# A change to a kernel

A Trainium2 kernel in raw Bass. Each change is traced through the code before it is run; then its result is given, and at the end why.

## The inputs

From the reference program:

~~~python
D_MODEL = 2048
BATCH = 1
SEQ = 256
DEPTH = 1
MIX_WIDTH = D_MODEL
MLA_WIDTH = D_MODEL // 2
HGRN_WIDTH = MIX_WIDTH - MLA_WIDTH
MLA_HEADS = 8
MLA_V_DIM = MLA_WIDTH // MLA_HEADS
MLA_NOPE_DIM = 128
MLA_ROPE_DIM = 64
MLA_Q_RANK = D_MODEL // 4
MLA_KV_RANK = D_MODEL // 8
ROPE_BASE = 10000.0
Q_BLOCK = 128
HGRN_HEADS = 8
HGRN_KEY_DIM = 128
HGRN_VAL_DIM = HGRN_WIDTH // HGRN_HEADS
HGRN_QK_WIDTH = HGRN_HEADS * HGRN_KEY_DIM
HGRN_CHUNK = 64
D_FF = 4 * D_MODEL
NORM_EPS = 1e-6
N_MOD = 6
IN_WIDTH = MLA_Q_RANK + MLA_KV_RANK + MLA_ROPE_DIM + 3 * HGRN_QK_WIDTH + 2 * HGRN_WIDTH
GRID_W = 64
WIN_R = 8
WIN_C = 16
ATTN_HEADS = 8
HEAD_DIM = 128
D_ATTN = ATTN_HEADS * HEAD_DIM
D_CONV = D_MODEL // 2
CONV_WIDTH = 31
CONV_PAD = CONV_WIDTH // 2
D_FF_2 = -(-8 * D_MODEL // (3 * 256)) * 256
EPS = 1e-6
IN_SPLITS = [D_ATTN, D_ATTN, D_ATTN, D_CONV, D_CONV, D_MODEL, D_MODEL]
N_IN = sum(IN_SPLITS)
_drawn_inputs = setup_inputs
def setup_inputs(seed=0):
    out = dict(first_inputs(seed))
    for name, value in second_inputs(seed + 1).items():
        if name != "x":
            out[name + "_2"] = value
    return out
def setup_inputs(seed=0):
    import zlib
    import numpy as np
    out = dict(_drawn_inputs(seed))
    spreads = {}
    factors = {'post_mix_g': 2.77,
     'pre_mlp_g': 2.831,
     'post_mlp_g': 2.819,
     'q_norm_g': 8.0,
     'kv_norm_g': 5.683,
     'hgrn_norm_g': 12.739,
     'hgrn_lb_logits_fwd': 3.093,
     'hgrn_lb_logits_bwd': 3.414,
     'rpb_2': 2.677,
     'conv_ln_b_2': 3.74,
     'b_dw_2': 2.782}
    for name, (base, spread) in spreads.items():
        noise = np.random.default_rng([zlib.crc32(name.encode()), seed]).standard_normal(out[name].shape)
        drawn = base * np.exp(spread * noise) if base else spread * noise
        out[name] = __import__('jax').numpy.asarray(drawn.astype(out[name].dtype))
    for name, factor in factors.items():
        out[name] = (out[name] * factor).astype(out[name].dtype)
    return out
~~~

## The kernel

This version passes the check below. Parts that the changes do not touch are left out, as marked.

~~~python
from contextlib import ExitStack
import numpy as np
import concourse.bass as bass
from concourse import mybir
F32 = mybir.dt.float32
F32R = mybir.dt.float32r
I32 = mybir.dt.int32
U8 = mybir.dt.uint8
ALU = mybir.AluOpType
ACT = mybir.ActivationFunctionType
AX = mybir.AxisListType
P = 128
# ... lines 13 to 19 left out
NW = 512
SLOTS = 4
MW = 1024
PAIRS = 2, 2, 2, 1, 1
BLOCKS = len(PAIRS)
FIRST_PAIR = [sum(PAIRS[:b]) for b in range(BLOCKS)]
WIDTH = [2 * P * n for n in PAIRS]
PIECE_ROWS = [4 // n for n in PAIRS]
PIECES = [DT // r for r in PIECE_ROWS]
PIECE_OF = [(b, p) for b in range(BLOCKS) for p in range(PIECES[b])]
FIRST_PIECE = [sum(PIECES[:b]) for b in range(BLOCKS)]
SHIFT_OPS = [sum(PIECE_ROWS[b] for b, _ in PIECE_OF[:n]) for n in range(len(PIECE_OF) + 1)]
OPENING_GROUPS = 2 * DT // 8
MOD_SLOTS = 4
UNBROKEN = "w_oa", "in_v"
# ... lines 35 to 88 left out
        later, earlier = blocks[:, 1].ravel()[None], blocks[:, 0].ravel()[None]
# ... lines 90 to 120 left out
def sides(pieces, chunks):
    return [(j, *piece) for j, piece in zip(chunks, pieces, strict=True)]
def plan_sides(phases):
    pieces = 0
    for ph in phases:
        ph.piece0 = pieces
        assert ph.iters == 1 or len(ph.side) % MOD_SLOTS == 0
        pieces += len(ph.side) * ph.iters
def plan(phases, uses):
    chunks, uses, panels, extras, halves = 0, list(uses), 0, 0, 0
    last = [None] * SLOTS
    for ph in phases:
        ph.chunk0, ph.use0, ph.panel0, ph.extra0, ph.half0 = chunks, list(uses), panels, extras, halves
        ph.last_before = list(last)
        for s in range(SLOTS):
            uses[s] += ph.slot_uses[s] * ph.iters
        ph.n_extra = sum(EXTRA[lin.kind] for lin, _, _ in ph.body)
# ... lines 138 to 144 left out
    return phases
def build(nc, d, out):
    ctx = ExitStack()
    with ctx:
# ... lines 149 to 195 left out
        ps = ctx.enter_context(nc.psum_tensor("ps", [P, 8, 512], F32))
# ... lines 197 to 288 left out
        in_v = lin(d["w_in_2"][0], acts, col0=2 * HEADS * P, width=NW, step=NW, kind="tokens_raw",
# ... lines 290 to 298 left out
        phases = plan([
            Phase("in_s", 1, [(in_q, 0, 0), (in_kv, 0, 0), (l_v, 0, 0)], outer=True),
            Phase("in_v", 1, [(l_v, 1, 0)], sides(gate_a[0:9], (0, 0, 1, 1, *range(2, 7)))),
# ... lines 302 to 314 left out
            Phase("in_v2", 1, [(in_v, i, 0) for i in range(2)]),
# ... lines 316 to 322 left out
        plan_sides(phases)
        by_name = {ph.name: ph for ph in phases}
# ... lines 325 to 327 left out
        lo_ready = sem("lo_ready")
        chunk_used = sem("chunk_used")
        half_ready = sem("half_ready")
        summed = sem("summed")
        scale_used, shift_used, gains_ready = sem("scale_used"), sem("shift_used"), sem("gains_ready")
# ... lines 333 to 358 left out
        def pieces_at(ph, j):
            return [(n, *piece) for n, (at_chunk, *piece) in enumerate(ph.side) if at_chunk == j]
# ... lines 361 to 363 left out
        def opening_slot(n, section):
            slot = 2 * (n % 2) + 1 - section
            return (mod_more, slot, more_landed[slot]) if n % 4 >= 2 else (mod_w, slot, mod_landed[slot])
# ... lines 367 to 370 left out
        def token_bank(ph, b):
            if ph.name == "in_s":
                return 2 * b
            return 6 if ph.name == "in_v" else 2 * bank_pair(ph, b)
# ... lines 375 to 475 left out
        o_2 = Tokens(y_2, row_2, partial=True, row_landed=row_2_landed)
        t_3 = Turn(y_2, column("mix_pre_g_2", 0, DT))
        att2 = Attention(None, v2_tok, prob2, prob2_t, heads_2, NA_SCALE, bias, lag=2)
        s_conv = Split(zc, HEADS, acts[:, HEADS:2 * HEADS])
        s_merged = Split(gate2, DT, acts)
        o_3 = Tokens(y_3, row_3, row_landed=row_3_landed)
        t_4 = Turn(y_3, column("ffn_pre_g_2", 0, DT))
        o_4 = Tokens(y_4, row_4, row_landed=row_4_landed, stream=False)
        last_of = {"w_or": o_1, "down_1": o_2, "out_2": o_3, "down_2": o_4}
        by_tokens = {"w_oa": o_1, "w_or": o_1, "down_0": o_2, "down_1": o_2, "out_2": o_3, "down_2": o_4}
        ADDED = (0, 0), (1, 0), (0, 1), (1, 1), (0, 2), (1, 2), (0, 3), (1, 3)
        def weighed(o, half, b):
            cut = slice(b * NW, (b + 1) * NW)
            if o is o_1:
                return xh_1[:, half, cut]
            if o.partial and b == D // NW - 1:
                return o.row[:, half * NW:(half + 1) * NW]
            return o.y[:, half, cut]
        def weighed_at(o, b, half):
            ph = by_name["out_2"]
            if b < D // NW - 1:
                return (summed, panel_seq(ph, 0, b) + 1) if half == 0 else o.weighed(b + 1)
            return o.weighed(4) if half == 0 else (summed, summed_all("out_2"))
        def added_at(o, half, quarter):
            return o.added(ADDED.index((half, quarter)) + 1 if o.stream else 4 * half + quarter + 1)
        dve_chain = sem("dve_chain")
        loads = sem("loads")
        const_set, cols_turned, cols_moved, x_parked = map(
            sem, ("const_set", "cols_turned", "cols_moved", "x_parked"))
        x_loads = sem("x_loads")
        late_loads = sem("late_loads")
        c_sig, c_silu = map(sem, ("c_sig", "c_silu"))
        lb_diff, lb_sig, f_sig, lb_done, f_done, k_done, ksum_done, q_done = map(
            sem, ("lb_diff", "lb_sig", "f_sig", "lb_done", "f_done", "k_done", "ksum_done", "q_done"))
        diag_mm, diag_moved = map(sem, ("diag_mm", "diag_moved"))
        ho_stat, ln_stat = Count(sem("ho_stat")), Count(sem("ln_stat"))
        level_mm, level_selected, level_updated, level_placed, off_mm, off_moved = map(
            sem, ("level_mm", "level_selected", "level_updated", "level_placed", "off_mm", "off_moved"))
        ho_mm, ho_moved, ho_sq, ho_sum, hg_sig, hg_gate, h_out, h_hi, h_lo = map(
            sem, ("ho_mm", "ho_moved", "ho_sq", "ho_sum", "hg_sig", "hg_gate", "h_out", "h_hi", "h_lo"))
        lat_squared, lat_stat, lat_scaled, lat_turned, lat_hi, lat_lo, kr_moved, kr_doubled = map(
            sem, ("lat_squared", "lat_stat", "lat_scaled", "lat_turned", "lat_hi", "lat_lo", "kr_moved", "kr_doubled"))
        pos_landed, angles, sines, rot_mm, rot_done = map(
            sem, ("pos_landed", "angles", "sines", "rot_mm", "rot_done"))
        bias_landed, bias_done, cb_sig, z_done, conv_step = map(
            sem, ("bias_landed", "bias_done", "cb_sig", "z_done", "conv_step"))
        ln_fold, ln_mm, ln_mean, ln_center, ln_sq, ln_norm, ln_sig, gates_sig = map(
            sem, ("ln_fold", "ln_mm", "ln_mean", "ln_center", "ln_sq", "ln_norm", "ln_sig",
                  "gates_sig"))
        gate_ready, out_stored = map(sem, ("gate_ready", "out_stored"))
        bias_rows, raw_rows = (t[:].rearrange("p s h i c -> p (s h i c)").rearrange("p (g n c) -> p g n c", n=8, c=GRID_W)
                               for t in (bias, bias_raw))
        block = ctx.enter_context(nc.Block())
        @block.sync
        def _(sp):
            def load_x():
                for half in range(2):
                    sp.dma_start(x_tok[:, half, :], d["x"][0, half * P:(half + 1) * P, :]).then_inc(x_loads, 16)
            def opening_piece(block, p, section):
                n = FIRST_PIECE[block] + p
                tile, slot, arrived = opening_slot(n, section)
                if n >= 4:
                    if section:
                        sp.wait_ge(scale_used, n - 3)
                    else:
                        sp.wait_ge(shift_used, SHIFT_OPS[n - 3])
                col, r = section * D + 2 * P * FIRST_PAIR[block], PIECE_ROWS[block]
                sp.dma_start(tile[:, slot, :].rearrange("p (k n) -> p k n", k=r),
                             w_mod[p * r * P:(p + 1) * r * P, col:col + WIDTH[block]]
                             .rearrange("(k p) n -> p k n", p=P)
                             ).then_inc(arrived, 16)
            def chunk(ph, it, j, first):
                b, k0, kn = ph.chunks[j]
                lin_, p0, stride = ph.body[b]
                free = freed(ph, it, j, first)
                if free is not None:
                    sp.wait_ge(lo_ready, free)
                row = (lin_.row_tile + k0) * P
                panel = p0 + it * stride
                src = lin_.w[row:row + kn * P, bass.ds(panel * lin_.step + lin_.col0, lin_.width)]
# ... lines 556 to 568 stand in the diff
            for n, (block, p) in enumerate(PIECE_OF):
                opening_piece(block, p, 1)
                opening_piece(block, p, 0)
                if n == 0:
                    load_x()
# ... lines 574 to 580 stand in the diff
                        load_x()
                if ph.iters > 1:
                    with sp.Fori(1, ph.iters) as it:
                        for j in range(ph.n_chunks):
                            chunk(ph, it, j, False)
                            for piece in pieces_at(ph, j):
                                side(ph, it, *piece)
            for g in range(8):
                half, quarter = divmod(g, 4)
                cut = slice(quarter * NW, (quarter + 1) * NW)
                sp.wait_ge(*o_4.added(g + 1))
                sp.dma_start(out[0, half * P:(half + 1) * P, cut], y_4[:, half, cut]).then_inc(out_stored, 16)
            sp.wait_ge(out_stored, 8 * 16)
        @block.gpsimd
        def _(pool):
            pool.dma_start(masks_i[:, :], d["masks"]).then_inc(late_loads, 16)
            for dst, src in vector_loads(d, v_rows, early=False):
                pool.dma_start(dst, src).then_inc(late_loads, 16)
            pool.dma_start(pos_i[:, :], d["positions"][0:1, :].to_broadcast([P, T])).then_inc(pos_landed, 16)
            ph = phases[0]
            for j in range(ph.n_chunks):
                b, k0, kn = ph.chunks[j]
                lin_, p0, _ = ph.body[b]
                if j == 0:
                    pool.wait_ge(shift_used, FIRST_CHUNK)
                if j >= SLOTS:
                    pool.wait_ge(lo_ready, j - SLOTS + 1)
                pool.dma_start(wide[0][:, j % SLOTS, 0:kn, 0:lin_.width],
                               lin_.w[k0 * P:(k0 + kn) * P,
                                      p0 * lin_.step + lin_.col0:p0 * lin_.step + lin_.col0 + lin_.width]
                               .rearrange("(k p) n -> p k n", p=P)).then_inc(first_landed[j % SLOTS], 16)
            tile, c0 = t_2.shift
            pool.wait_ge(mods_done, 10)
            pool.wait_ge(*o_1.power(8))
            for k in range(DT):
                if k >= 4:
                    pool.wait_ge(*t_2.lo(k - 3))
                pool.wait_ge(*t_2.hi(k + 1))
                pool.tensor_scalar(ring[:, k % 4, :], acts[:, k, 0, :].bitcast(F32), tile[:, c0 + k:c0 + k + 1], None,
                                   ALU.subtract).then_inc(t_2.ring.sem, 1)
            pool.wait_ge(gate_ready, 2)
            pool.dma_start(gate_row[0, :].rearrange("(k p) -> p k", p=P), gate_col[:, :],
                           allow_slow_non_contiguous=True).then_inc(gate_stored, 16)
            pool.wait_ge(gate_stored, 16)
            pool.dma_start(row_2[:, :], gate_row[0:1, :].to_broadcast([P, D])).then_inc(row_2_landed, 16)
            pool.wait_ge(summed, summed_all("down_1"))
            pool.wait_ge(*t_3.turned(DT))
            for r in range(GRID_ROWS):
                for i in range(GRID_ROWS):
                    src = bass.AP(d["rpb_2"].tensor,
                                  (i - r + WIN_R - 1) * RPB_W + WIN_C - 1 - (GRID_W - 1),
                                  [[1, GRID_W], [RPB_H * RPB_W, HEADS], [1, GRID_W]])
                    rows = slice((r % 2) * GRID_W, (r % 2 + 1) * GRID_W)
                    pair = r * GRID_ROWS + i
                    pool.wait_ge(chunk_used, chunk_seq(by_name["in_c"], pair // 4, 2 * (pair % 4)) + 1)
                    pool.dma_start(bias_raw[rows, r // 2, :, i, :], src).then_inc(bias_landed, 16)
            pool.wait_ge(ln_norm, 2 * HEADS)
            pool.dma_start(row_3[:, :], d["mix_post_g_2"][0:1, :].to_broadcast([P, D])).then_inc(row_3_landed, 16)
            pool.wait_ge(extra, extra_all("gate_up"))
            pool.dma_start(row_4[:, :], d["ffn_post_g_2"][0:1, :].to_broadcast([P, D])).then_inc(row_4_landed, 16)
        @block.tensor
        def _(pe):
            def panel(ph, it, b, first):
                lin_ = ph.body[b][0]
                seq, pair = panel_seq(ph, it, b), bank_pair(ph, b)
                if not (first and ph.panel0 + b < 2):
                    pe.wait_ge(summed, seq - 1)
                ids = chunk_ids(ph, b)
                for j in ids:
                    _, k0, kn = ph.chunks[j]
                    slot = j % SLOTS
                    pe.wait_ge(lo_ready, chunk_seq(ph, it, j) + 1)
                    if first and b == 0 and ph.name in ready and ph.name not in turns:
                        pe.wait_ge(*ready[ph.name](k0 + kn))
                    for k in range(kn):
                        kk = k0 + k
                        if first and b == 0 and ph.name in turns:
                            pe.wait_ge(*ready[ph.name](kk + 1))
                        at_first, at_last = j == ids[0] and k == 0, j == ids[-1] and k == kn - 1
                        order = [(n, low) for n, lows in enumerate(((0, 1), (1, 0))) for low in lows]
                        if at_first:
                            order = [(n, low) for n in range(2) for low in range(2)]
                        for n, low in order:
                            c, bank = lin_.tiles[n], 2 * pair + n
                            if low:
                                mm = pe.matmul(ps[:, bank, 0:T], w_lo[:, slot, k, c:c + P], lin_.act[:, kk, 0, :],
                                               start=False, stop=at_last and n == 0, skip_group_check=True)
                            else:
                                mm = pe.matmul(ps[:, bank, :], w_hi[:, slot, k, c:c + P], lin_.act[:, kk, :, :],
                                               start=at_first, stop=at_last and n == 1, skip_group_check=True)
                    mm.then_inc(chunk_used, 1)
                    beside(ph, j, first)
            def token_chunk(ph, j, halves=(0, 1)):
                b, k0, kn = ph.chunks[j]
                lin_, bank, slot = ph.body[b][0], token_bank(ph, b), j % SLOTS
                ids = chunk_ids(ph, b)
                if halves[0] == 0:
                    pe.wait_ge(lo_ready, chunk_seq(ph, 0, j) + 1)
                for k in range(kn):
                    at_first, at_last = j == ids[0] and k == 0, j == ids[-1] and k == kn - 1
                    hi, lo = (wide[i][:, slot, k, 0:lin_.width] for i in (1, 2))
# ... lines 682 to 687 left out
                if halves[-1] == 1:
                    mm.then_inc(chunk_used, 1)
                elif j == ids[-1]:
                    mm.then_inc(last_of[ph.name].first_half.sem, 1)
            def token_panel(ph, b):
                lin_ = ph.body[b][0]
                seq = panel_seq(ph, 0, b)
                if ph.name == "in_v":
# ... lines 696 to 700 left out
                ids = chunk_ids(ph, b)
# ... lines 702 to 774 left out
            def beside(ph, j, first):
                if ph.name == "in_v":
# ... lines 777 to 842 left out
            def scale_piece(block, p):
                n = FIRST_PIECE[block] + p
                w, rows = WIDTH[block], PIECE_ROWS[block]
                tile, slot, arrived = opening_slot(n, 1)
# ... lines 847 to 849 left out
                for k in range(rows):
                    turn, strip = divmod(rows * p + k, STRIPS)
                    c = DT + rows * p + k
                    mm = pe.matmul(ps[strip * STRIP:(strip + 1) * STRIP, 6, 0:w],
                                   silu_c[:, c:c + 1].to_broadcast([P, STRIP]),
                                   tile[:, slot, k * w:(k + 1) * w], start=turn == 0,
                                   stop=turn == DT // STRIPS - 1, skip_group_check=True)
                mm.then_inc(scale_used, 1)
            def block_columns(block):
                tiles = 2 * PAIRS[block]
                pe.wait_ge(shift_used, SHIFT_OPS[FIRST_PIECE[block] + PIECES[block]])
# ... lines 861 to 884 left out
            def opening_chunk(block, c):
                ph, j = phases[0], 3 * FIRST_PAIR[block] + c
# ... lines 887 to 1076 left out
            for ph in phases[1:]:
# ... lines 1078 to 1088 left out
        def _(act):
            def round_chunk(ph, it, j, first):
                b, _, kn = ph.chunks[j]
                lin_, slot = ph.body[b][0], j % SLOTS
                if ph is phases[0]:
                    act.wait_ge(first_landed[slot], 16 * (j // SLOTS + 1))
                else:
                    uses = ph.use0[slot] - phases[0].slot_uses[slot] + it * ph.slot_uses[slot] + j // SLOTS + 1
                    act.wait_ge(landed[slot], uses * 16)
                free = freed(ph, it, j, first)
                if free is not None:
                    act.wait_ge(chunk_used, free)
                if lin_.by_token:
                    act.copy(wide[1][:, slot, 0:kn, 0:lin_.width],
                             wide[0][:, slot, 0:kn, 0:lin_.width]).then_inc(hi_ready, 1)
                else:
                    act.copy(w_hi[:, slot, 0:kn, 0:lin_.width],
                             w_raw[:, slot, 0:kn, 0:lin_.width]).then_inc(hi_ready, 1)
# ... lines 1107 to 1111 left out
            def evict(ph, it, b, first):
                lin_ = ph.body[b][0]
                seq = panel_seq(ph, it, b)
                act.wait_ge(chunk_used, chunk_seq(ph, it, chunk_ids(ph, b)[-1]) + 1)
                if lin_.by_token:
                    token_squares(ph, b)
# ... lines 1118 to 1127 left out
            def token_squares(ph, b):
                lin_, p0, _ = ph.body[b]
                kind, bank = lin_.kind, token_bank(ph, b)
                seq = panel_seq(ph, 0, b)
                if kind in ("tokens_raw", "tokens_part"):
                    cut = slice(p0 * lin_.step, p0 * lin_.step + lin_.width)
                    o = lin_.out[:, :, cut] if kind == "tokens_raw" else by_tokens[ph.name].y[:, :, cut]
                    if seq:
                        act.wait_ge(summed, seq)
                    act.copy(o, ps[:, bank:bank + 2, 0:lin_.width]).then_inc(summed, 1)
                    if ph.name == "in_s" and b < 2:
                        act.wait_ge(summed, seq + 1)
                        latent_squares(b)
                    return
                o = by_tokens[ph.name]
                if ph.name in last_of and b == ph.n_panels - 1:
                    return
                if kind == "tokens_add":
                    act.wait_ge(summed, panel_seq(ph, 0, b) + 1)
                for half in range(2):
                    if b or half:
                        act.wait_ge(*o.squared(2 * b + half))
                    if kind == "tokens":
                        if half == 1:
                            act.wait_ge(*o.weighed(b + 1))
                        src = ps[:, 2 * bank_pair(ph, b) + half, :]
                    else:
                        src = o.y[:, half, b * NW:(b + 1) * NW]
                    if o is o_1 and b and half == 0:
                        act.wait_ge(*o.power(2 * b))
                    if o is o_2 and b >= 2 and half == 0:
                        act.wait_ge(*o.power(2 * (b - 1)))
                    if o.stream and b >= 1 and not o.partial:
                        act.wait_ge(*o.power(2 * (b - 1) + half))
                    act.activation(square, src, ACT.Square,
                                   accum_out=y_sums[:, half, b:b + 1]).then_inc(o.squared.sem, 1)
                    if o.stream and b and not o.partial:
                        weighed_square(o, b - 1, half)
                if o is o_1:
                    weighed_square(o, b, 0, 2 * b + 2)
                    weighed_square(o, b, 1, 2 * b + 2)
                if o is o_2 and b:
                    weighed_square(o, b - 1, 0)
                    weighed_square(o, b - 1, 1)
# ... lines 1172 to 1219 left out
                for i, half, cut in pieces():
                    if i:
                        act.wait_ge(*t.squared(i))
                    act.activation(square, x_tok[:, half, cut], ACT.Square,
                                   accum_out=x_sums[:, half, i // 2:i // 2 + 1]).then_inc(t.squared.sem, 1)
                root(x_root[:, :], t.stat)
                act.wait_ge(*t.stat(3))
                for i, half, cut in sorted(pieces(), key=lambda p: p[1]):
                    act.activation(t.xh[:, half, cut], x_tok[:, half, cut], ACT.Identity,
                                   scale=x_root[:, half:half + 1]).then_inc(t.scaled.sem, 1)
            def square_last(o, ph, half):
                b = ph.n_panels - 1
                act.wait_ge(*o.squared(2 * b + half))
                if o.stream:
                    act.wait_ge(*o.power(7 if half else 6))
                if o.partial:
                    if half:
                        act.wait_ge(summed, panel_seq(ph, 0, b) + 1)
                    else:
                        act.wait_ge(*o.half_added(1))
                    src = o.y[:, half, b * NW:(b + 1) * NW]
                else:
                    if half:
                        act.wait_ge(chunk_used, chunk_seq(ph, 0, ph.n_chunks - 1) + 1)
                    else:
                        act.wait_ge(*o.first_half(1))
                    src = ps[:, 2 * bank_pair(ph, b) + half, :]
                act.activation(square, src, ACT.Square,
                               accum_out=y_sums[:, half, b:b + 1]).then_inc(o.squared.sem, 1)
            def scale_half(o, t, half, quarter):
                act.wait_ge(*t.stat(3 * half + 3))
                act.wait_ge(*added_at(o, half, quarter))
                cut = slice(quarter * NW, (quarter + 1) * NW)
                act.activation(t.xh[:, half, cut], x_tok[:, half, cut], ACT.Identity,
                               scale=x_root[:, half:half + 1]).then_inc(t.scaled.sem, 1)
            def turn_high(t, tiles):
                for k in tiles:
                    src = ps[:, 4 + k // 2 % 4, k % 2 * T:(k % 2 + 1) * T]
                    act.wait_ge(*t.turned((k | 1) + 1))
                    if t.shift is not None:
                        tile, c0 = t.shift
                        if k == 0:
                            act.wait_ge(mods_done, 10)
                            act.wait_ge(gains_ready, BLOCKS + 1)
                        act.activation(acts[:, k, 0, :], src, ACT.Identity, scale=t.gain[:, k:k + 1],
                                       bias=tile[:, c0 + k:c0 + k + 1]).then_inc(t.hi.sem, 1)
                    else:
                        act.activation(acts[:, k, 0, :], src, ACT.Identity,
                                       scale=t.gain[:, k:k + 1]).then_inc(t.hi.sem, 1)
            def root(ap, stat, half=0):
                act.wait_ge(*stat(3 * half + 1))
                act.activation(ap, ap, ACT.Sqrt).then_inc(stat.sem, 1)
            def split_tiles(s, first, end):
                for k in range(first, end, 2):
                    act.copy(s.dst[:, k:k + 2, 0, :], s.src[:, k:k + 2, :]).then_inc(s.hi.sem, 1)
            def move_values(tok, turned, moved):
                flat = tok.rearrange("p s h d -> p (s h d)")
                for i in range(4):
                    act.wait_ge(*turned(4 * i + 4))
                    act.copy(flat[:, i * 512:(i + 1) * 512], ps[:, 4 + i, :]).then_inc(moved.sem, 1)
            def attention_step(a, u):
                if a.lag <= u < UNITS + a.lag:
                    v = u - a.lag
                    h, half = a.unit(v)
                    act.wait_ge(*a.turned(v + 1))
                    if h >= 2:
                        act.wait_ge(*a.out(h - 1))
                    act.copy(a.prob_t[:, h % 2, :, half * P:(half + 1) * P],
                             ps[:, 6, 0:T].rearrange("p (s q) -> p s q", s=2)).then_inc(a.moved.sem, 1)
                for w in a.scored_at(u):
                    act.wait_ge(*a.maxed(2 * w + 2))
                    if w >= a.depth:
                        act.wait_ge(*a.turned(w - a.depth + 1))
                    src = a.score_place(w) if a.bias is None else a.prob[:, w % a.depth, :]
                    act.activation(a.prob[:, w % a.depth, :], src, ACT.Exp, bias=small[:, w, 1:2],
                                   scale=a.scale if a.bias is None else 1.0,
                                   accum_out=small[:, w, 2:3]).then_inc(a.exped.sem, 1)
                h = a.head_at(u - a.lag)
                if h is not None:
                    act.wait_ge(*a.out(h + 1))
# ... lines 1300 to 1305 stand in the diff
                        latent_high()
                if ph.name == "in_f":
                    if j == 12:
                        move_values(att1.v_tok[:], att1.v_turned, att1.v_moved)
                    if 14 <= j < 14 + att1.steps:
                        attention_step(att1, j - 14)
                    forget_step(j)
                    if j == 36:
                        keep_rows(1)
                if ph.name == "in_hg" and j == 0:
                    keep_rows(2)
                if ph.name in ("in_hg", "w_oa"):
                    hgrn_step(j if ph.name == "in_hg" else by_name["in_hg"].n_chunks + j)
                if ph.name == "w_or":
                    if j == 6:
                        keep_row(o_1)
                    if j == 12:
                        load_root()
                    if j == 15:
                        keep_rows(3)
                if ph.name == "down_0" and j == 5:
                    keep_rows(4)
                if (ph.name, j) in (("down_1", 57), ("out_2", 28)):
                    o = by_tokens[ph.name]
                    weighed_square(o, 2, 0, 6)
                    weighed_square(o, 2, 1, 6)
                if ph.name == "in_g" and j % 3 == 2 and (j - 2) // 3 < ATT_STEPS:
                    attention_step(att2, (j - 2) // 3)
                if ph.name == "att_o":
                    if 2 <= j <= 5:
                        for k in (2 * j - 4, 2 * j - 3):
                            act.wait_ge(ln_center, k + 1)
                            act.activation(cb[:, k, :], zc[:, k, :], ACT.Square).then_inc(ln_sq, 1)
                    if j == 6:
                        act.activation(gate2[:, DT:, :], gate2[:, DT:, :], ACT.Sigmoid).then_inc(gates_sig, 1)
                    if j == 8:
                        root(rstd[:, :], ln_stat)
                    if j in (12, 13):
                        for k in range(4 * j - 48, 4 * j - 44):
                            act.wait_ge(ln_norm, k + 1)
                            act.activation(cb[:, k, :], zc[:, k, :], ACT.Sigmoid,
                                           bias=column("conv_ln_b_2", k)).then_inc(ln_sig, 1)
                    if j in (14, 15):
                        act.wait_ge(ln_norm, HEADS + 4 * (j - 13))
                        split_tiles(s_conv, 4 * j - 56, 4 * j - 52)
                if ph.name == "conv_o" and j in (5, 7, 9, 11):
                    act.wait_ge(extra, ph.extra0 + j - 3)
                    split_tiles(s_merged, j - 5, j - 3)
                if ph.name == "in_qk" and first and j == 4:
                    act.activation(cb[:, 4:8, :], cb[:, 4:8, :], ACT.Sigmoid).then_inc(cb_sig, 1)
            def move_vectors(tiles):
                for t in tiles:
                    rows = min(P, N_COLUMNS - t * P)
                    act.wait_ge(cols_turned, tiles[-1] + 1)
                    act.copy(cols[:, t * P:t * P + rows],
                             ps[:, 4 + t // 4, (t % 4) * P:(t % 4) * P + rows]).then_inc(cols_moved, 1)
            def start():
                for dst, src in vector_loads(d, v_rows, early=True):
                    act.dma_start(dst, src).then_inc(loads, 16)
                act.dma_start(consts[:, :], d["consts"]).then_inc(loads, 16)
                move_vectors([0])
                act.wait_ge(cols_moved, 1)
                act.activation(silu_c[:, 0:DT], column("c", 0, DT), ACT.Sigmoid).then_inc(c_sig, 1)
                act.wait_ge(x_loads, 32)
                turn_norm(t_1)
                move_vectors(range(1, V_TILES))
                for half in range(2):
                    for quarter in range(4):
                        act.wait_ge(*t_1.turned(8 * half + 2 * quarter + 2))
                        act.copy(x_turned[:, 4 * quarter:4 * quarter + 4, half * P:(half + 1) * P],
                                 ps[:, quarter, :].rearrange("p (i t) -> p i t", i=4)).then_inc(x_parked, 1)
                act.wait_ge(x_parked, 8)
                for block in range(BLOCKS):
                    for c in range(KEPT):
                        round_chunk(phases[0], 0, 3 * FIRST_PAIR[block] + c, True)
                    scale_row(block)
                    act.wait_ge(gains_ready, block + 1)
                    for k in range(2 * FIRST_PAIR[block], 2 * (FIRST_PAIR[block] + PAIRS[block])):
                        act.activation(acts[:, k, 0, :], x_turned[:, k, :], ACT.Identity, scale=gains[:, k:k + 1],
                                       bias=mods[:, k:k + 1]).then_inc(t_1.hi.sem, 1)
                    for c in range(KEPT, BLOCK_CHUNKS[block]):
                        round_chunk(phases[0], 0, 3 * FIRST_PAIR[block] + c, True)
                    if block == 0:
                        act.wait_ge(angles, 2)
                        act.activation(cos_sin[:, :, :], ang[:, 0:2, :], ACT.Sin).then_inc(sines, 1)
            def scale_row(block):
                act.wait_ge(scale_used, FIRST_PIECE[block] + PIECES[block])
                if block:
# ... lines 1394 to 1401 stand in the diff
                    act.activation(lb[:, 0, :], lb[:, 0, :], ACT.Sigmoid).then_inc(lb_sig, 1)
                    act.activation(lb[:, 2, :], lb[:, 2, :], ACT.Sigmoid).then_inc(lb_sig, 1)
                if j in (33, 37):
                    i = (33, 37).index(j)
                    act.wait_ge(summed, by_name["in_f"].panel0 + 4 * i + 4)
                    f = (hf, hb)[i]
                    act.activation(f[:, :, :], f[:, :, :], ACT.Sigmoid).then_inc(f_sig, 1)
                if j in (34, 35, 38, 39):
                    i, quad = divmod((34, 35, 38, 39).index(j), 2)
                    f = (hf, hb)[i]
                    act.wait_ge(f_sig, i + 1)
                    act.wait_ge(lb_done, 2)
                    for h in range(4 * quad, 4 * quad + 4):
                        act.activation(f[:, h, :], f[:, h, :], ACT.Identity, scale=lb[:, 2 * i + 1, h:h + 1],
                                       bias=lb[:, 2 * i, h:h + 1]).then_inc(f_done, 1)
            def hgrn_step(g):
                if g == 4:
                    act.wait_ge(diag_mm, 1)
                    act.copy(a_near, ps[:, 4, :].rearrange("p (u t) -> p u t", t=STRIP)).then_inc(diag_moved, 1)
                if g == 18:
                    act.wait_ge(level_selected, N_STEPS)
                    for strip in range(STRIPS):
                        rows = slice(strip * STRIP, (strip + 1) * STRIP)
                        ins = act.copy(a_units[rows, :, rows], a_near[rows])
                    ins.then_inc(level_placed, 1)
                if g == 19:
                    act.wait_ge(level_mm, N_STEPS + 1)
                    for strip in range(STRIPS):
                        rows = slice(strip * STRIP, (strip + 1) * STRIP)
                        cut = slice((strip ^ 1) * STRIP, ((strip ^ 1) + 1) * STRIP)
                        ins = act.copy(a_units[rows, :, cut], ps[rows, 4, :].rearrange("p (u t) -> p u t", t=STRIP))
                    ins.then_inc(level_placed, 1)
                if g == 21:
                    act.wait_ge(level_mm, N_STEPS + 2)
                    for half in range(2):
                        rows, cut = slice(half * 64, half * 64 + 64), slice(64 - half * 64, P - half * 64)
                        ins = act.copy(a_units[rows, :, cut],
                                       ps[rows, 6:8, :].rearrange("p k (u t) -> p (k u) t", t=64))
                    ins.then_inc(level_placed, 1)
                if g == 22:
                    flat = a_off[:].rearrange("p s h t -> p (s h t)")
                    for i in range(4):
                        act.wait_ge(off_mm, 4 * i + 4)
                        act.copy(flat[:, i * 512:(i + 1) * 512], ps[:, 4 + i, :]).then_inc(off_moved, 1)
                    act.wait_ge(summed, summed_all("in_hg"))
                    act.activation(hb[:, :, :], hg[:, :, :], ACT.Sigmoid).then_inc(hg_sig, 1)
                if g == 24:
                    flat = qb[:].rearrange("p h t -> p (h t)")
                    squared = kf[:].rearrange("p h t -> p (h t)")
                    for i in range(4):
                        cut = slice(i * 512, (i + 1) * 512)
                        act.wait_ge(ho_mm, 2 * i + 2)
                        act.copy(flat[:, cut], ps[:, 4 + i, :]).then_inc(ho_moved, 1)
                        act.wait_ge(ho_moved, i + 1)
                        act.activation(squared[:, cut], flat[:, cut], ACT.Square).then_inc(ho_sq, 1)
                if g == 26:
                    root(rstd[:, :], ho_stat)
                if g == 29:
                    for i in range(2):
                        heads = slice(4 * i, 4 * i + 4)
                        act.wait_ge(h_out, 2 * i + 2)
                        act.copy(acts[:, HEADS + 4 * i:HEADS + 4 * i + 4, 0, :], qb[:, heads, :]).then_inc(h_hi, 1)
            def load_root():
                act.activation(spare[:, 1:2], spare[:, 0:1], ACT.Sqrt)
            def boundary(o, t, before, ph):
                square_last(o, before, 0)
                root(y_root[:, 0:1], o.stat, 0)
                weighed_square(o, 3, 0, 7)
                root(x_root[:, 0:1], t.stat, 0)
                scale_half(o, t, 0, 0)
                square_last(o, before, 1)
                weighed_square(o, 3, 1, 8)
                root(y_root[:, 1:2], o.stat, 1)
                round_chunk(ph, 0, 0, True)
                root(x_root[:, 1:2], t.stat, 1)
                scale_half(o, t, 1, 0)
                scale_half(o, t, 0, 1)
                scale_half(o, t, 1, 1)
                turn_high(t, range(4))
                for quarter in range(1, 4):
# ... lines 1482 to 1501 left out
            hooks = {"in_v": latent_norm,
# ... lines 1503 to 1505 left out
            follow_stream(act, phases[1:], split, evict, hooks, beside, after_opening,
# ... lines 1507 to 1509 left out
        def _(dve):
# ... lines 1511 to 1515 left out
            def remainder(ph, it, j):
                b, _, kn = ph.chunks[j]
                lin_, slot = ph.body[b][0], j % SLOTS
                dve.wait_ge(hi_ready, chunk_seq(ph, it, j) + 1)
                cut = (slice(None), slot, slice(0, kn), slice(0, lin_.width))
# ... lines 1521 to 1527 left out
            def beside(ph, it, j, first):
                for piece in pieces_at(ph, j):
                    modulation(ph, it, first, *piece)
                if ph.name == "in_v":
# ... lines 1532 to 1574 left out
            def modulation(ph, it, first, n, section, r, i):
                slot = (ph.piece0 + n) % MOD_SLOTS
                landings = len(PIECE_OF) // 4 + (ph.piece0 + n) // MOD_SLOTS + 1
                dve.wait_ge(mod_landed[slot], 16 * landings + it * (16 * (len(ph.side) // MOD_SLOTS)))
                acc = (mod_acc_2 if section == 2 else mod_acc)[:, i, :]
                c = silu_c[:, bass.ds(it * 2 + (DT + r), 1)]
                if first and r == 0:
                    ins = dve.tensor_scalar(acc, mod_w[:, slot, :], c, None, ALU.mult)
                else:
                    dve.wait_ge(side_products, piece_seq(ph, it, n) - 1)
                    ins = dve.scalar_tensor_tensor(acc, mod_w[:, slot, :], c, acc, ALU.mult, ALU.add)
# ... lines 1586 to 1600 left out
            def evict(ph, it, b, first):
# ... lines 1602 to 1621 left out
                elif lin_.kind == "gated":
                    o = lin_.out[:, tiles, :]
                    dve.tensor_tensor(o, o, tmp, ALU.mult).then_inc(extra, 1)
                elif lin_.kind == "gated_add":
# ... lines 1626 to 1629 left out
                elif lin_.kind == "gate":
# ... lines 1631 to 1643 left out
            def token_evict(ph, b):
# ... lines 1645 to 1651 left out
                dve.wait_ge(chunk_used, chunk_seq(ph, 0, chunk_ids(ph, b)[-1]) + 1)
                if kind == "tokens_add":
# ... lines 1654 to 1657 left out
                    elif b:
# ... lines 1659 to 1724 left out
            def add_last(o, ph, half):
                b = ph.n_panels - 1
                if o.partial:
                    if half:
                        dve.wait_ge(chunk_used, chunk_seq(ph, 0, ph.n_chunks - 1) + 1)
# ... lines 1730 to 1924 left out
            def start():
# ... lines 1926 to 1931 left out
                for block in range(BLOCKS + 1):
# ... lines 1933 to 1936 left out
                    for p in range(n):
# ... lines 1938 to 1941 left out
                        if block:
                            for c, at_piece in enumerate(LATER_LO[n, BLOCK_CHUNKS[block - 1]], KEPT):
                                if at_piece == p:
                                    remainder(phases[0], 0, 3 * FIRST_PAIR[block - 1] + c)
                        if 0 < block < BLOCKS:
                            for c, at_piece in enumerate(FIRST_LO[n]):
                                if at_piece == p:
                                    remainder(phases[0], 0, 3 * FIRST_PAIR[block] + c)
# ... lines 1950 to 1954 left out
                    if block == 0:
                        for c in range(KEPT):
                            remainder(phases[0], 0, c)
            def shift_piece(block, p):
                n = FIRST_PIECE[block] + p
                width, rows = WIDTH[block], PIECE_ROWS[block]
                tile, slot, arrived = opening_slot(n, 0)
# ... lines 1962 to 1965 left out
                for k in range(rows):
                    w = tile[:, slot, k * width:(k + 1) * width]
# ... lines 1968 to 1970 left out
                    else:
                        dve.wait_ge(shift_used, SHIFT_OPS[n] + k)
                        ins = dve.scalar_tensor_tensor(acc, w, c, acc, ALU.mult, ALU.add)
                    ins.then_inc(shift_used, 1)
# ... lines 1975 to 2160 left out
            hooks = {"in_v": latent_norm, "in_qk": gate_z,
                     "att_o": before_att_o, "conv_o": before_conv_o, "out_2": before_out_2}
            start()
            follow_stream(dve, phases[1:], split, evict, hooks, beside,
# ... lines 2165 to 2167 left out
def follow_stream(eng, phases, split, evict, hooks, beside, opening=None, boundary=None, boundaries=()):
    def run(ph, it, first, before, after):
        for b in range(len(ph.body)):
            ids = chunk_ids(ph, b)
# ... lines 2172 to 2174 left out
            elif b or not before or before[0].name not in AHEAD:
# ... lines 2176 to 2178 left out
            if ph.name in AHEAD and b + 1 < len(ph.body):
                split(ph, it, b + 1, first, chunk_ids(ph, b + 1))
            elif ph.name in AHEAD:
# ... lines 2182 to 2184 left out
            elif b:
                evict(ph, it, b - 1, first)
            elif before:
                evict(*before)
            elif opening:
# ... lines 2190 to 2196 left out
    before = None
    for ph, after in zip(phases, [*phases[1:], None]):
# ... lines 2199 to 2203 left out
        before = (ph, ph.iters - 1, last, ph.iters == 1)
def chunk_ids(ph, b):
    return [j for j, (bb, _, _) in enumerate(ph.chunks) if bb == b]
# ... lines 2207 to 2241 left out
~~~

## The check

Each version is built for the chip and then run in the instruction-level simulator with its race detector on. The run must end, and the outputs must be finite and agree with the reference within bounds. A version can fail by a data race, a semaphore race, a deadlock, NaN or inf, wrong values, a read of memory that it has not written, or a refusal by the build. The simulator fills memory that was never written with NaN and refuses most reads of bytes that still belong to an earlier tile.

## Change 1, to the kernel above

~~~diff
--- before.py
+++ after.py
@@ -556,13 +556,20 @@
                 slot = j % SLOTS
                 to = wide[0][:, slot, 0:kn, 0:lin_.width] if lin_.by_token else w_raw[:, slot, 0:kn, 0:lin_.width]
                 sp.dma_start(to, src.rearrange("(k p) n -> p k n", p=P)).then_inc(landed[slot], 16)
+            def early_pieces(ph, j):
+                if ph.name == "in_v" and j < 2:
+                    return [] if j else pieces_at(ph, 0) + pieces_at(ph, 1)
+                return pieces_at(ph, j)
             def side(ph, it, n, section, r, i):
                 slot = (ph.piece0 + n) % MOD_SLOTS
                 if ph.piece0 + n >= MOD_SLOTS:
                     sp.wait_ge(side_products, piece_seq(ph, it, n) - (MOD_SLOTS - 1))
-                elif n == 0:
-                    sp.wait_ge(scale_used, len(PIECE_OF))
-                    sp.wait_ge(shift_used, SHIFT_OPS[-1])
+                else:
+                    last_use = len(PIECE_OF) - 4 + slot // 2
+                    if slot % 2 == 0:
+                        sp.wait_ge(scale_used, last_use + 1)
+                    else:
+                        sp.wait_ge(shift_used, SHIFT_OPS[last_use + 1])
                 col = section * D + i * MW
                 sp.dma_start(mod_w[:, slot, :], w_mod[bass.ds(it * (2 * P) + r * P, P), col:col + MW]
                              ).then_inc(mod_landed[slot], 16)
@@ -574,7 +581,7 @@
             for ph in phases[1:]:
                 for j in range(ph.n_chunks):
                     chunk(ph, 0, j, True)
-                    for piece in pieces_at(ph, j):
+                    for piece in early_pieces(ph, j):
                         side(ph, 0, *piece)
                     if ph.name == "w_oa" and j == 12:
                         sp.wait_ge(ho_mm, HEADS)
@@ -1300,6 +1307,9 @@
                     act.copy(a.dst[:, h, 0, :], ps[:, 7, 0:T]).then_inc(a.hi.sem, 1)
             def beside(ph, it, j, first):
                 if ph.name == "in_v":
+                    if j < 2:
+                        act.wait_ge(chunk_used, chunk_ids(phases[0], j)[-1] + 1)
+                        token_squares(phases[0], j)
                     if j == 4:
                         latent_scale()
                     if j == 7:
@@ -1394,8 +1404,7 @@
                     act.wait_ge(opening_mm, block)
                 act.copy(scale_rows[:, 0:WIDTH[block]], ps[:, 6, 0:WIDTH[block]]).then_inc(row_out, 1)
             def after_opening():
-                for b in range(3):
-                    token_squares(phases[0], b)
+                token_squares(phases[0], 2)
             def forget_step(j):
                 if j == 32:
                     act.wait_ge(lb_diff, 2)
~~~

### Trace

1. The diff, hunk by hunk.
- SP, `early_pieces`: for `in_v`, returns the pieces of chunks 0 and 1 together at j=0 and none at j=1. It touches the DMAs into `mod_w` and `mod_landed`.
- SP, `side`: for the first four pieces, replaces one full wait on `scale_used`/`shift_used` with one wait per slot.
- SP loop: the first-trip loop calls `early_pieces`.
- ACT, `beside`: at `in_v` j=0 and j=1, adds a `chunk_used` wait and `token_squares(phases[0], j)`. This reads PSUM banks 0-1 and 2-3 and increments `summed`.
- ACT, `after_opening`: keeps only `token_squares(phases[0], 2)`, on banks 4-5.

2. Constants. The opening pairs tiles up to 2*8, so DT is 16. `PIECE_ROWS` is 2,2,2,4,4 and `PIECES` is 8,8,8,4,4, so `len(PIECE_OF)` is 32. `opening_slot` puts a piece in `mod_w` when n % 4 is 0 or 1, at slot `2 * (n % 2) + 1 - section`. Scale (section 1) uses slots 0 and 2; shift (section 0) uses 1 and 3.

3. Does each new wait cover the last opening reader of its slot? `last_use = 32 - 4 + slot // 2`.
- Slot 0 gives 28. Pieces with n % 4 == 0 end at 28, and the wait is `scale_used >= 29`.
- Slot 2 gives 29, the last n % 4 == 1, and the wait is 30.
- Slot 1 waits `SHIFT_OPS[29]`, every row operation of pieces 0 to 28; slot 3 waits `SHIFT_OPS[30]`.
- Pieces 30 and 31 live in `mod_more`, so dropping their part of the old wait exposes nothing in `mod_w`.

4. Who reads each slot? `scale_piece` takes `opening_slot(n, 1)` on PE and ends with `mm.then_inc(scale_used, 1)`. The Trainium skill's TensorE page says matmuls complete in program order, so 29 means piece 28's reads are over. `shift_piece` takes section 0 on DVE, and every row ends `ins.then_inc(shift_used, 1)`. Later rows also wait `SHIFT_OPS[n] + k`, so that count is ordered too. An even slot has no DVE reader in the opening, and an odd slot has no PE reader. The overwrite hazard is closed per slot.

5. Was the old guard on n == 0 covering pieces 1, 2 and 3 too? Yes, by SP order. The new `else` now runs for each of n = 0 to 3, so none loses its guard. `in_s` has no side list, so `in_v` has `piece0` = 0. Phases after `in_v` start at 9 or more and take the first branch.

6. Landing counts. Each `mod_w` slot got 8 opening landings, and `modulation` waits `16 * (32 // 4 + 0 + 1)` = 144 for pieces 0 to 3. The ninth landing supplies that. The eighth was consumed before the new DMA is issued, so no two DMAs share a slot's semaphore in flight. Pieces 2 and 3 go to slots 2 and 3, not on top of pieces 0 and 1. Piece 4, still at chunk 2, waits on `side_products` as before.

7. Can SP stall in a circle? The four DMAs now precede chunk 1. The old wait also stood between chunk 0 and chunk 1 and asked for more (32 scale pieces). The new counts come from opening work that needs no `in_v` chunk. Order on SP is j=0: chunk, pieces 0-3; j=1: chunk alone; j=2: chunk, piece 4; j=6: chunk, piece 8. Every piece is issued exactly once.

8. ACT, the `chunk_used` counts. `in_s` is outer with three bodies, and `j = 3 * FIRST_PAIR[block] + c` gives 24 chunks, so body b owns b, b+3, ... The last ids are 21 and 22, and the new waits are 22 and 23. Reading banks 0-1 at 22 leaves chunks 22 and 23 possibly running, in banks 2-3 and 4-5 by `return 2 * b`. `in_v` uses bank 6. No bank is shared, so the collision rule of the PSUM page is respected. Reading 2-3 at 23 leaves only 4-5 and 6-7. The body of `opening_chunk` is left out; these counts assume it keeps the chunk order that the slot rotation already depends on.

9. Can those counts arrive while ACT waits? Chunks 21 and 22 are rounded in ACT's `start`, and their remainders come in DVE's `start`, at `block == BLOCKS`. Both precede the streams, so ACT waits on nothing it has yet to issue there.

10. Are the destinations safe two chunks earlier? Chunk 21 needs the last pair's `acts`, which need `gains`, so the opening's scale and shift work is over by then. Only chunks 22 and 23 differ, and they read `acts` and `wide` slots 2 and 3. The placement of `lin_.out` is left out.

11. `summed` order. `panel_seq` gives 0, 1, 2. Body 0 copies without a wait and makes it 1; body 1 waits 1 and makes it 2; body 2 waits 2. Each latent copy still waits `seq + 1` before `latent_squares`. All three increments stay on ACT, so thresholds elsewhere keep their meaning.

12. Is body 2 issued after both others? If ACT reached `after_opening` before `beside` at j=0 and j=1, its wait for `summed >= 2` would hang. `run` shows the branch `elif b or not before ...` ahead of `elif opening:`, but the lines that call `beside` are left out. Two facts bear on it. `token_squares` has no `chunk_used` wait of its own, so body 2 needs `in_v` chunk 3 rounded first, with `freed` reaching 24; a head of chunks therefore precedes the opening call. `latent_scale` at j == 4 needs the latent statistics, so j=4 falls after it. For `w_oa`, the other `UNBROKEN` phase, `hgrn_step` is keyed to individual chunks, which fits `beside` interleaved with rounding. j=0 and j=1 then lie in the head. This is an inference, not a printed line.

13. Removed waits in `after_opening`: only body 1's wait on `summed`, which moves with its call. Body 2's operands and banks are unchanged.

14. Weighing. The slot waits are exact, the bank reads are disjoint, and every count is reachable. The riskiest new access is ACT's read of banks 0-1 with chunks 22 and 23 in flight, closed by `act.wait_ge(chunk_used, chunk_ids(phases[0], j)[-1] + 1)`. The remaining doubt is the hidden order of step 12, which would show as a deadlock. The forecast is a pass.

Verdict before the run: it passes the check (chance of passing: 76 in 100).

### Result

The version passed the check. It also gave the right result on a Trainium2 chip.

## Why change 1 passed

A near version failed with a data race:

~~~text
PsumBankConflict: PSUM bank conflict (core 0): PE WRITE(ps) and the earlier Activation READ(ps) both use PSUM bank 0, partitions 0-31, and nothing orders them: the earlier instruction is Activation instruction #83 and engine PE is only synchronized with Activation instructions through #80.
Prior Instruction I-12900 : ACT TensorCopy out=[dt.float32@q_tok_97_set:[[1024, 128], [1, 1024]]] in=[dt.float32@ps_set:[[4096, 128], [1, 1024]]]  update:S[summed]++1
[cut]
~~~

From that version to this one:

~~~diff
--- before.py
+++ after.py
@@ -1309,4 +1309,5 @@
                 if ph.name == "in_v":
                     if j < 2:
+                        act.wait_ge(chunk_used, chunk_ids(phases[0], j)[-1] + 1)
                         token_squares(phases[0], j)
                     if j == 4:
~~~

In `beside`, ACT now copies the `in_s` results of bodies 0 and 1 while later chunks may still be running. `token_squares` has no `chunk_used` wait in its `tokens_raw` branch, and `if seq:` skips even the `summed` wait for body 0.

The line that keeps the copy right is `act.wait_ge(chunk_used, chunk_ids(phases[0], j)[-1] + 1)`. With 24 chunks in three bodies, it waits for 22 at j=0 and 23 at j=1. `token_bank` gives `2 * b`, so chunks 22 and 23 then write only banks 2-3 and 4-5, and `in_v` starts at bank 6.

The near version lacks only that line. Its message names an ACT read of `ps` into `q_tok`, 1024 wide, meeting a PE write in bank 0 that nothing orders. The PE instruction is cut off. It is likely a body 0 matmul up to chunk 21: the added line orders only PE work before the ACT read, and it removes the conflict. The rule comes from the message, and the Trainium skill's PSUM page agrees: two engines must not touch one bank and quadrant at once.

The other risk, the reuse of `mod_w`, is held by the per-slot `scale_used` and `shift_used` waits. Weakening them was not run.

The trace in hindsight. The forecast was right, for the right reason: step 8 decided it, and step 14 named the very line that the near version lacks.

Step 13 is false in "only body 1's wait on `summed`". The moved calls also carry `act.wait_ge(summed, seq + 1)` before each `latent_squares`, so three `summed` waits move, at 1, 1 and 2.

Step 9's "at `block == BLOCKS`" rests on the unprinted `KEPT`: only chunks with c at or above it are taken there, while smaller c go through `FIRST_LO` at block 4.

Step 12 was an inference over left-out lines, and step 8 assumed the body of `opening_chunk`. The pass shows no deadlock from the hidden order, which settles step 12's doubt.

When a PSUM copy is moved earlier on its engine, check that a wait of its own, or one still ahead of it on that engine, covers the last matmul into its banks, and count which chunks that wait still leaves running and in which banks.
